# A change to a kernel

A Trainium2 kernel in raw Bass. Each change is traced through the code before it is run; then its result is given, and at the end why.

## The inputs

From the reference program:

~~~python
D_MODEL = 1024
BATCH = 1
SEQ = 512
DEPTH = 1
CHUNK = 64
Q_BLOCK = 128
PLE_DIM = 256
D_MIX = D_MODEL
D_ATTN = D_MIX // 2
D_CONV = D_MIX - D_ATTN
N_HEADS_A = 4
HEAD_DIM_V = D_ATTN // N_HEADS_A
HEAD_DIM_QK = HEAD_DIM_V // 2
CONV_WIDTH = 3
N_IN_PARTS = 8
D_IN = 4 * D_ATTN + 4 * D_CONV
EPS = 1e-6
SUBLN_EPS = 1e-5
N_META = 16
MLA_HEADS = 8
MLA_Q_RANK = 384
MLA_KV_RANK = 256
MLA_NOPE = 128
MLA_ROPE = 64
MLA_V = 128
ROPE_HALF = MLA_ROPE // 2
ROPE_THETA = 10000.0
GLA_HEADS = 4
GLA_DK = D_MODEL // 2
GLA_DV = D_MODEL
GLA_HK = GLA_DK // GLA_HEADS
GLA_HV = GLA_DV // GLA_HEADS
GLA_GATE_RANK = 16
GLA_TAU = 16.0
GLA_CHUNK = 16
PEER_HEADS = 8
PEER_NKEYS = 128
PEER_EXPERTS = PEER_NKEYS * PEER_NKEYS
PEER_QDIM = 256
PEER_HALF = PEER_QDIM // 2
PEER_TOPK = 16
PEER_BLOCK = 16
SPLITS = (MLA_Q_RANK, MLA_KV_RANK, MLA_ROPE, GLA_DK, GLA_DK, GLA_DV, GLA_GATE_RANK, GLA_DV, D_MODEL, D_MODEL)
_drawn_inputs = setup_inputs
def setup_inputs(seed=0):
    out = dict(first_inputs(seed))
    for name, value in second_inputs(seed + 1).items():
        if name != "x":
            out[name + "_2"] = value
    return out
def setup_inputs(seed=0):
    import zlib
    import numpy as np
    out = dict(_drawn_inputs(seed))
    spreads = {}
    factors = {'lambda_k1': 2.709,
     'lambda_q2': 2.903,
     'subln_gain': 3.712,
     'post_norm_gain': 2.822,
     'ple_norm_gain': 4.058,
     'norm_mix_2': 3.971,
     'mla_q_norm_2': 8.0,
     'mla_kv_norm_2': 8.0,
     'qn_nope_2': 8.0,
     'qn_pe_2': 8.0,
     'kn_nope_2': 8.0,
     'kn_pe_2': 8.0,
     'gla_b_a_2': 3.8,
     'gla_norm_2': 22.13,
     'norm_ffn_2': 25.768}
    for name, (base, spread) in spreads.items():
        noise = np.random.default_rng([zlib.crc32(name.encode()), seed]).standard_normal(out[name].shape)
        drawn = base * np.exp(spread * noise) if base else spread * noise
        out[name] = __import__('jax').numpy.asarray(drawn.astype(out[name].dtype))
    for name, factor in factors.items():
        out[name] = (out[name] * factor).astype(out[name].dtype)
    return out
~~~

## The kernel

This version passes the check below. Parts that the changes do not touch are left out, as marked.

~~~python
from contextlib import ExitStack
import numpy as np
import concourse.bass as bass
from concourse import mybir
F32 = mybir.dt.float32
BF16 = mybir.dt.bfloat16
F32R = mybir.dt.float32r
U32 = mybir.dt.uint32
ALU = mybir.AluOpType
ACT = mybir.ActivationFunctionType
AX_X = mybir.AxisListType.X
P = 128
D = 1024
KD = D // P
T = 512
TT = T // P
META = 16
TM = T + META
# ... lines 19 to 26 left out
ROPE = 64
SCALE_M = (128 + ROPE) ** -0.5
HG = 4
# ... lines 30 to 38 left out
HALF = 64
# ... lines 40 to 56 left out
for _name, _n in (("ident", P), ("ones", P), ("heads64", P), ("rot", P), ("iota", P), ("dist", T),
                  ("levels", 8 * P), ("reset", TM), ("cos", TM), ("sin", TM)):
# ... lines 59 to 61 left out
VEC = {}
_at = 0
for _name, _n in (("pre", 8), ("mix", 8), ("subln", 1), ("conv", 12), ("post", 8), ("ple", 8), ("qnorm", 3),
                  ("kvnorm", 2), ("qn", 1), ("kn", 1), ("qp", 1), ("kp", 1), ("ba", 4), ("gnorm", 2),
# ... lines 66 to 70 left out
WEIGHTS = ([(name, 8, 256, True) for name in FRONT]
           + [(f"wo{m}", 8, 256, True) for m in range(4)] + [("ple", 2, 1024, False)]
           + [(f"pg{m}", 8, 256, True) for m in range(4)]
# ... lines 74 to 80 stand in the diff
           + [(f"{g}{m}", 8, 256, True) for m in range(4) for g in ("tb", "ob")]
           + [(f"w2{m}", 8, 256, True) for m in range(4)] + [(f"pq{m}", 8, 256, True) for m in range(HP)])
WSLOT = 2048
PIECE = 512
NW = 4
NU = 2
WN = {w[0]: n for n, w in enumerate(WEIGHTS)}
WAT = {}
_at = 0
for _name, _k, _n, _ in WEIGHTS:
# ... lines 91 to 93 left out
UNITS_A = [(h, i) for h in range(HA) for i in range(TT)]
UNITS_M = [(h, i) for h in range(HM) for i in range(TT)]
# ... lines 96 to 107 stand in the diff
    jobs += [("S", 0), ("S", 1)]
    for u, (h, i) in enumerate(UNITS_A):
# ... lines 110 to 127 left out
    for n, name in enumerate(PARTS):
        jobs.append(({"qn": "uqn", "qp": "uqp", "kn": "kn"}[name[0:2]], int(name[2:])))
        if n == 0:
            jobs.append(("ss", "kpe"))
        if n >= 1:
            jobs.append(("ss", PARTS[n - 1]))
        if n == 1:
            jobs.append(("rot", "kpe"))
        if n >= 3 and PARTS[n - 3][0:2] == "qp":
            jobs.append(("rot", int(PARTS[n - 3][2:])))
# ... lines 138 to 140 left out
    for u, (h, i) in enumerate(UNITS_M):
# ... lines 142 to 145 left out
            jobs.append(("MS", u + 2))
        if u in SIDE_M:
# ... lines 148 to 154 stand in the diff
            jobs.append(("z", h + 1))
        jobs += [("lev", h, 4), ("lev", h, 5), ("oa", h), ("lev", h, 6), ("lev", h, 7), ("kd", h), ("st", h), ("go", h)]
    jobs.append(("gg", 0))
    jobs += [("ss", f"g{h}") for h in range(HG)]
    jobs += [("gg", h) for h in range(1, HG)]
# ... lines 160 to 188 left out
def build(nc, A):
    ctx = ExitStack()
    with ctx:
        def sb(name, shape, dt=F32):
            return ctx.enter_context(nc.sbuf_tensor(name, shape, dt))
        def sem(name):
            return ctx.enter_context(nc.semaphore(name))
# ... lines 196 to 199 left out
        wring, wparts = both("wring", [P, (NW + NU) * WSLOT])
# ... lines 201 to 210 left out
        def C(name, a=0, b=None):
            at, n = CONST[name]
            return cst[:, at + a:at + (n if b is None else b)]
        def V(name, i=0):
            at, _ = VEC[name]
            return vec[:, at + i:at + i + 1]
        def view(start, *dims):
            n = int(np.prod(dims))
            assert start + n <= AREA, (start, dims)
            flat = area[:, start:start + n]
            if len(dims) == 1:
                return flat
            if len(dims) == 2:
                return flat.rearrange("p (a b) -> p a b", a=dims[0])
            return flat.rearrange("p (a b c) -> p a b c", a=dims[0], b=dims[1])
        def blocks(start, width=T):
# ... lines 227 to 263 left out
        ckv = view(17024, 2, TM)
# ... lines 265 to 267 left out
        kp = sq_hi[:, 3 * TM:4 * TM]
        rot_tmp = view(19584, 1056)
        gq = sqbuf[:, 0:HG * T].rearrange("p (a b) -> p a b", a=HG)
        gk = view(21376, HG, TM)
        gv = view(15488, TT, 1024)
# ... lines 273 to 277 left out
        gaT = view(23488, TM)
# ... lines 279 to 291 left out
        at = 10240
# ... lines 293 to 315 left out
            flat2 = ap.bitcast(BF16).rearrange("p (z n) -> p z n", z=2)
            return [flat2[:, z, :].rearrange("p (a b) -> p a b", a=dims[0]) for z in range(2)]
        h_hl = halves(sqbuf[:, 0:KD * T], KD)
        def split_halves(hi, lo, *dims):
            return [ap.bitcast(BF16).rearrange("p (a b) -> p a b", a=dims[0]) for ap in (hi, lo)]
        u_raw = [wring[:, 4096:8192], view(16384, 4096)]
        u_raw3 = [r.rearrange("p (k n) -> p k n", k=KD) for r in u_raw]
        u_hl = [split_halves(wring[:, 8192:10240], wring[:, 0:2048], KD),
                split_halves(wring[:, 10240:12288], wring[:, 2048:4096], KD)]
        v_raw = [view(0, EG, D), view(4096, EG, D)]
        v_hl = [halves(view(8192, 4096), EG), halves(view(12288, 4096), EG)]
        gslot = [ones_at[:, 2048 * i:2048 * i + 2048].rearrange("p (n j t) -> p n j t", n=PIECES, j=EG)
                 for i in range(2)]
        coef = [rt[:, :, :].rearrange("p a b -> p (a b)")[:, 0:2048].rearrange("p (j t) -> p j t", j=EG),
# ... lines 330 to 332 left out
        wa2_sb = C("dist")[0:16, :]
# ... lines 334 to 348 left out
        query_up = sem("query_up")
# ... lines 350 to 367 left out
        stats_ready = sem("stats_ready")
        exp_done = sem("exp_done")
# ... lines 370 to 375 stand in the diff
        cumulated = sem("cumulated")
# ... lines 377 to 422 left out
        def flat(key):
            return pair(key).rearrange("p a b -> p (a b)")
        def when_filled(eng, key):
            eng.wait_ge(filled[JOB[key] % NPAIR], JOB[key] // NPAIR + 1)
        def when_emptied(eng, key):
            eng.wait_ge(emptied[JOB[key] % NPAIR], JOB[key] // NPAIR + 1)
        def fills(ins, key):
            ins.then_inc(filled[JOB[key] % NPAIR], 1)
        def empties(ins, key):
            ins.then_inc(emptied[JOB[key] % NPAIR], 1)
        def slot(ring, index, name):
            _, k, n, _ = WEIGHTS[WN[name]]
# ... lines 435 to 444 left out
        def norm_sq(name):
            k = NORM[name]
            return sqbuf if NORMS[k][2] else small_sq[k % 2]
# ... lines 448 to 452 left out
        def _(sp):
            sp.dma_start(vec[:, :], A["vecs"]).then_inc(first_consts, 16)
            sp.dma_start(cst[:, 0:2 * P], A["consts"][:, 0:2 * P]).then_inc(first_consts, 16)
            for m in range(4):
                sp.dma_start(resid[:, 2 * m:2 * m + 2, 0:T], A["xT"][:, 2 * m:2 * m + 2, :]).then_inc(x_first[m], 16)
                part = slice(512 * m, 512 * m + 512)
                sp.dma_start(wring[:, part], A["weights"][:, part]).then_inc(w_first[m], 16)
            for g, (name, k, n, _) in enumerate(WEIGHTS):
# ... lines 461 to 463 left out
                if before == "pg3":
                    for m in range(4):
# ... lines 466 to 471 stand in the diff
                sp.dma_start(wring[:, at:at + k * n],
# ... lines 473 to 488 left out
            def load_u(g):
                if g >= 2:
                    sp.wait_ge(u_split, g - 1)
                sp.dma_start(u_raw[g % 2], A["uT"][g, :, :]).then_inc(u_in[g % 2], 16)
# ... lines 493 to 550 left out
        def _(pe):
# ... lines 552 to 558 left out
            def pieces(width):
                return ((0, 0, HALF_M), (HALF_M, HALF_M, HALF_M)) if width == TM else ((0, 0, T),)
            def project(key, name, tiles, src, k_tiles, width=T):
# ... lines 562 to 565 left out
                base = MF.start if width == TM else 0
                for a, m in enumerate(tiles):
                    for at, src_at, n in pieces(width):
                        c = base + a * 512 + at
                        for k in range(k_tiles):
                            mm = pe.matmul(out[:, c:c + n], w[:, k, m * P:(m + 1) * P],
                                           src[:, k, src_at:src_at + n], start=(k == 0), stop=(k == k_tiles - 1))
# ... lines 573 to 576 left out
            def three(out, a_parts, b_parts, first, last):
                (a_up, a_low), (b_up, b_low) = a_parts, b_parts
                pe.matmul(out, a_up, b_up, start=first, stop=False)
                pe.matmul(out, a_up, b_low, start=False, stop=False)
# ... lines 581 to 587 stand in the diff
                out = flat(key)
# ... lines 589 to 601 stand in the diff
                claim(key)
                up, low = split_arrived(f"{key[0]}{key[1]}")
                for m in range(2):
                    d = slice(m * P, (m + 1) * P)
                    for n, k in enumerate(order):
                        if (key[1] == 0 if first is None else first) and m == 0 and n % 2 == 0:
                            pe.wait_ge(pair_split, 4 * turn + n // 2 + 1)
                        mm = three(pair(key)[:, m, :], (up[:, k, d], low[:, k, d]),
                                   (parts[0][:, k, :], parts[1][:, k, :]), n == 0, n == KD - 1)
                fills(mm, key)
            def tokens_h(key, tiles):
                name = f"{key[0]}{key[1]}"
                claim(key)
                up, low = split_arrived(name)
                for a, t in enumerate(tiles):
                    n = P if t < TT else META
                    for k in range(KD):
                        mm = three(flat(key)[0:n, a * 256:a * 256 + 256], h_parts(k, t * P, n),
                                   (up[:, k, :], low[:, k, :]), k == 0, k == KD - 1)
                fills(mm, key)
            def tokens(key, name, tiles, src, k_tiles, col0, width):
# ... lines 623 to 627 left out
                for t in tiles:
                    n = P if t < TT else META
                    t0 = META + t * P if t < TT else 0
                    for c in range(0, width, 512):
                        for k in range(k_tiles):
                            mm = pe.matmul(out[0:n, at:at + 512], src[:, k, t0:t0 + n],
# ... lines 634 to 640 stand in the diff
                sq = norm_sq(name)
                out = flat(key)
                base = MF.start if width == TM else 0
                for a, starts in enumerate(groups):
# ... lines 645 to 651 stand in the diff
                key = ("ss", name)
                if pairs[0] == 0:
                    claim(key)
                sq = norm_sq(name)[:, 0:KD * width].rearrange("p (k t) -> p k t", k=KD)
                for m in pairs:
                    pe.wait_ge(squares, 4 * BIG.index(name) + m + 1)
                    for k in (2 * m, 2 * m + 1):
                        for at, n in ((0, T), (T, META)) if width == TM else ((0, T),):
                            mm = pe.matmul(flat(key)[:, at:at + n], ones, sq[:, k, at:at + n],
# ... lines 661 to 663 left out
            ident, ones, heads64 = C("ident"), C("ones"), C("heads64")
# ... lines 665 to 667 left out
            fills(pe.matmul(flat(("lam",))[:, 0:2], ones, small[:, 0:2], start=True, stop=True), ("lam",))
            def first_query(m):
# ... lines 670 to 677 left out
                up, low = W_parts("q0")
# ... lines 679 to 685 left out
            def first_key():
                key = ("k", 0)
                claim(key)
                up, low = split_arrived("k0")
# ... lines 690 to 695 left out
            def first_value():
                key = ("v", 0)
                claim(key)
                up, low = split_arrived("v0")
# ... lines 700 to 767 left out
            def mix_out(m, a, ks):
# ... lines 769 to 771 left out
                up, low = split_arrived(f"wo{m}")
# ... lines 773 to 801 left out
            def latent_query(c, pairs):
# ... lines 803 to 805 left out
                up, low = split_arrived(f"cq{c}")
                for m in pairs:
                    pe.wait_ge(gained_low, 4 + m + 1)
                    for k in (2 * m, 2 * m + 1):
                        for a in range(2 - c):
                            d = slice(a * P, (a + 1) * P)
                            mm = three(pair(key)[:, a, :], (up[:, k, d], low[:, k, d]),
# ... lines 813 to 815 left out
            big_sums("mix", TM, (0, 1, 2))
            latent_query(0, (0,))
# ... lines 818 to 834 stand in the diff
                if kind == "qn":
                    if m == 0:
                        pe.wait_ge(normed, NORM["cq"] + 1)
                    project(("uqn", m), f"uqn{m // 2}", (2 * (m % 2), 2 * (m % 2) + 1), cq, 3)
                elif kind == "qp":
                    project(("uqp", m), "uqp", (2 * m, 2 * m + 1), cq, 3)
                else:
                    if m == 0:
                        pe.wait_ge(normed, NORM["ckv"] + 1)
                    project(("kn", m), "ukv0", (m,), ckv, 2, TM)
            def sum_part(name):
                kind = name[0:2]
                if kind == "qn":
                    sums(name, ones, [[0], [T]])
                elif kind == "qp":
                    sums(name, heads64, [[0], [T]])
                else:
                    sums(name, ones, [[0]], TM)
# ... lines 853 to 859 stand in the diff
                    rotate_key()
                if n >= 3 and PARTS[n - 3][0:2] == "qp":
                    m = int(PARTS[n - 3][2:])
                    claim(("rot", m))
                    pe.wait_ge(normed, NORM[f"qp{m}"] + 1)
                    for a in range(2):
                        mm = pe.matmul(pair(("rot", m))[:, a, :], C("rot"), qp[:, 2 * m + a, :], start=True, stop=True)
                    fills(mm, ("rot", m))
            sum_part(PARTS[-1])
            for t in range(TT + 1):
                tokens(("mv", t), "ukv1", (t,), ckv, 2, 0, 1024)
            def scores_m(u):
                h, i = UNITS_M[u]
                key = ("MS", u)
                claim(key)
# ... lines 875 to 880 stand in the diff
                for at, n in ((0, HALF_M), (HALF_M, HALF_M)) if nk == TM else ((0, nk),):
                    pe.matmul(out[:, at:at + n], qn[:, h, i * P:(i + 1) * P], kn[:, h, at:at + n], start=True, stop=False)
                    mm = pe.matmul(out[:, at:at + n], qp[r:r + 64, h // 2, i * P:(i + 1) * P], kp[r:r + 64, at:at + n],
                                   start=False, stop=True)
                fills(mm, key)
            def side_m(key):
                g = key[0]
                if g == "gq":
# ... lines 889 to 898 stand in the diff
                when_emptied(pe, ("MT", TT * h + TT - 1))
# ... lines 900 to 903 left out
                fills(pe.matmul(flat(key)[:, 0:T], mvm[0:META, h * P:(h + 1) * P], mptm[0:META, :],
# ... lines 905 to 907 left out
            for u, (h, i) in enumerate(UNITS_M):
# ... lines 909 to 912 left out
                for b in range(i + 1):
                    pe.transpose(flat(("MT", u))[:, b * P:(b + 1) * P],
                                 mp[:, u % 3, META + b * P:META + (b + 1) * P], ident)
                fills(pe.transpose(flat(("MT", u))[0:META, 512:640], mp[:, u % 3, 0:META], ident), ("MT", u))
# ... lines 917 to 938 left out
            def gate_quarter(h, q):
# ... lines 940 to 943 left out
                up, low = split_arrived(f"ta{h}") if q == 0 else W_parts(f"ta{h}")
                d = slice(m * P, (m + 1) * P)
                for k in range(4 * (q % 2), 4 * (q % 2) + 4):
                    mm = three(pair(key)[:, m, :], (up[:, k, d], low[:, k, d]), h_parts(k, 0, T), k == 0, k == KD - 1)
                if q == 3:
                    fills(mm, key)
            def output_quarter(h, q):
# ... lines 951 to 955 left out
                for k in range(4 * (q % 2), 4 * (q % 2) + 4):
                    mm = pe.matmul(pair(key)[:, m, :], W(f"oa{h}")[:, k, m * P:(m + 1) * P], ya[:, k, :],
# ... lines 958 to 966 stand in the diff
                key = ("kd", h)
# ... lines 968 to 971 left out
                fills(pe.transpose(flat(key)[0:META, 512:640], kl[0][:, T:TM], ident), key)
            def inside_chunks(h):
# ... lines 974 to 976 left out
                for e in range(2):
                    for c in range(TT):
                        pe.matmul(pair(key)[:, e, c * P:(c + 1) * P], gv[:, c, h * HV + e * P:h * HV + (e + 1) * P],
# ... lines 980 to 1033 left out
            def raw_query(h, pairs):
# ... lines 1035 to 1037 left out
                up, low = split_arrived(f"pq{h}")
# ... lines 1039 to 1076 left out
            def pre(g):
                pe.wait_ge(u_split, g + 1)
                for j in range(EG):
                    if g:
                        pe.wait_ge(gelu_done, EG * (g - 1) + j + 1)
                    hidden(ps[:, j, :], u_hl[g % 2], j).then_inc(pre_done, 1)
# ... lines 1083 to 1134 left out
        def _(act):
# ... lines 1136 to 1140 left out
            def copy_out(key, dst, src, func=ACT.Copy, scale=1.0):
                when_filled(act, key)
                empties(act.activation(dst, src, func, scale=scale), key)
            def square(name, dst, src):
                k = NORM[name]
                back = 1 if (NORMS[k][2] or NORMS[k - 1][2]) else 2
                if k >= back:
                    when_filled(act, ("ss", NORMS[k - back][0]))
                act.activation(dst, src, ACT.Square).then_inc(squared, 1)
# ... lines 1150 to 1159 left out
            def square_two(name, m, src, width=T):
# ... lines 1161 to 1163 left out
                dst = sqbuf[:, 0:KD * width].rearrange("p (k t) -> p k t", k=KD)[:, 2 * m:2 * m + 2, :]
                act.activation(dst, src, ACT.Square).then_inc(squares, 1)
# ... lines 1166 to 1180 left out
            act.activation(W_parts("k0")[0], W("k0"), ACT.Copy).then_inc(part_rounded, 1)
# ... lines 1182 to 1184 left out
            def round_h(turn, name, width):
                for k in range(KD):
# ... lines 1187 to 1190 left out
                    act.activation(h_upper[:, k, 0:width], normed_x[:, k, 0:width], ACT.Copy).then_inc(h_rounded_k, 1)
# ... lines 1192 to 1213 left out
            def round_pair(n, parts, k, src):
                act.wait_ge(pair_made, n + 1)
                act.activation(parts[0][:, k:k + 2, :], src[:, k:k + 2, :], ACT.Copy).then_inc(pair_rounded, 1)
# ... lines 1217 to 1264 left out
            for m in range(4):
                when_filled(act, ("ple", m))
                square_two("ple", m, pair(("ple", m)))
                copy_out(("ple", m), eT[:, 2 * m:2 * m + 2, :], pair(("ple", m)))
# ... lines 1269 to 1271 left out
            for m in range(4):
                copy_out(("pg", m), sgT[:, 2 * m:2 * m + 2, :], pair(("pg", m)), ACT.Sigmoid)
# ... lines 1274 to 1279 left out
            when_filled(act, ("ss", "mix"))
            when_emptied(act, ("cq", 0))
# ... lines 1282 to 1295 stand in the diff
                key = part_job(name)
                sq = norm_sq(name)
                when_filled(act, key)
                if name[0:2] == "kn":
                    square(name, sq[:, 0:TM], flat(key)[:, MF])
                else:
                    square(name, sq[:, 0:1024].rearrange("p (a b) -> p a b", a=2), pair(key))
# ... lines 1303 to 1307 left out
            for t in range(TT + 1):
                if t < TT:
                    copy_out(("mv", t), mv[:, t, :], flat(("mv", t)))
                else:
                    copy_out(("mv", t), mvm[0:META, :], flat(("mv", t))[0:META, :])
# ... lines 1313 to 1323 left out
            def copy_gv(g, t):
                key = ("gv", g, t)
                cols = slice(256 * g, 256 * g + 256)
                if t < TT:
                    copy_out(key, gv[:, t, cols], flat(key)[:, 0:256])
                else:
                    copy_out(key, gvm[0:META, cols], flat(key)[0:META, 0:256])
            exps_m(0)
            exps_m(1)
            for u, (h, i) in enumerate(UNITS_M):
# ... lines 1334 to 1337 left out
                act.activation(mptm[0:META, i * P:(i + 1) * P], flat(key)[0:META, 512:640], ACT.Copy)
                empties(act.activation(mpt[:, i, 0:i + 1, :], flat(key)[:, 0:(i + 1) * P].rearrange(
                    "p (b t) -> p b t", b=i + 1), ACT.Copy), key)
                if u in SIDE_M:
                    key = SIDE_M[u]
                    g, m = key[0:2]
# ... lines 1344 to 1354 stand in the diff
            def decay_terms(h):
                key = ("z", h)
# ... lines 1357 to 1362 left out
                act.activation(la, flat(key)[:, 0:TM], ACT.Identity, bias=V("ba", h))
                empties(act.activation(b, flat(key)[:, 0:TM], ACT.Abs, bias=V("ba", h)), key)
                when_emptied(act, key)
# ... lines 1366 to 1372 stand in the diff
            for h in range(HG):
                b = bc[h % 2]
# ... lines 1375 to 1414 left out
            def sigmoid(m):
                if m < 2:
                    act.wait_ge(pair_made, 8 + HG)
# ... lines 1418 to 1441 left out
            act.activation(h_hl[0], hs, ACT.Copy).then_inc(h_rounded, 1)
            def query(h):
# ... lines 1444 to 1447 left out
                if HP - 4 <= h < HP - 2:
                    name = f"pq{h + 2}"
                    act.wait_ge(w_in[WN[name] % NW], 16 * (WN[name] // NW + 1))
                    act.activation(W_parts(name)[0], W(name), ACT.Copy).then_inc(query_up, 1)
            def round_u(g):
# ... lines 1453 to 1457 left out
                act.activation(u_hl[g % 2][0], u_raw3[g % 2], ACT.Copy).then_inc(u_rounded, 1)
# ... lines 1459 to 1481 left out
            def round_v(g):
# ... lines 1483 to 1485 left out
                act.activation(v_hl[g % 2][0], v_raw[g % 2], ACT.Copy).then_inc(v_rounded, 1)
            def round_coefs(g):
                for j in range(EG):
                    act.wait_ge(coef_mult, EG * g + j + 1)
                    act.activation(c_hl[g % 2][0][:, j, :], coef[g % 2][:, j, :], ACT.Copy).then_inc(coef_rounded, 1)
# ... lines 1491 to 1503 left out
            act.activation(w_hi, entT[:, 2, :], ACT.Copy).then_inc(gates_rounded, 1)
# ... lines 1505 to 1530 left out
        def _(dve):
# ... lines 1532 to 1536 left out
            def inverse(name, width):
                dve.wait_ge(rooted, NORM[name] + 1)
                return rt[:, NORM[name] % 2, 0:width]
            def scale_by(dst, src, gain, r, last=None):
                ins = dve.scalar_tensor_tensor(dst, src, gain, r, ALU.mult, ALU.mult)
                if last:
                    ins.then_inc(normed, 1)
# ... lines 1544 to 1570 left out
            def split_norm(turn, name, gain, width, between={}):
# ... lines 1572 to 1576 left out
                for k in range(KD):
                    ins = dve.scalar_tensor_tensor(normed_x[:, k, 0:width], resid[:, k, 0:width], V(gain, k), r,
# ... lines 1579 to 1590 left out
            def stats_a(u):
# ... lines 1592 to 1596 left out
                for m in range(2):
                    ins = dve.scalar_tensor_tensor(probs[:, u % 3, m, 0:nk], C("dist", T - nk, T), -SLOPES[h] / SCALE_A,
# ... lines 1599 to 1619 left out
            def conv_part(m):
                for a in (2 * m, 2 * m + 1):
                    dst = mixin[:, 4 + a, :]
# ... lines 1623 to 1693 left out
            def scale_latent(c):
                r = rt[:, NORM["mix"] % 2, 0:T]
                when_filled(dve, ("cq", c))
                if c == 0:
                    ins = dve.tensor_tensor(cq[:, 0:2, :], pair(("cq", 0)), r.unsqueeze(1).to_broadcast([P, 2, T]),
                                            ALU.mult)
                else:
                    ins = dve.tensor_tensor(cq[:, 2, :], flat(("cq", 1))[:, 0:T], r, ALU.mult)
                empties(ins, ("cq", c))
            split_norm(1, "mix", "mix", TM, {3: lambda: scale_latent(0), 6: lambda: scale_latent(1)})
            when_emptied(dve, ("cq", 1))
            r = inverse("cq", T)
            for k in range(3):
                scale_by(cq[:, k, :], cq[:, k, :], V("qnorm", k), r, k == 2)
# ... lines 1708 to 1714 stand in the diff
                when_filled(dve, key)
                empties(dve.tensor_tensor(tmp, turned, sin, ALU.mult), key)
                link(dve.tensor_tensor(dst, dst, cos, ALU.mult))
                when_emptied(dve, key)
                dve.tensor_tensor(dst, dst, tmp, ALU.add).then_inc(roped, 1)
            def part(name):
# ... lines 1721 to 1723 left out
                if kind == "kn":
                    return kn[:, m, :], flat(key)[:, MF], r[:, 0:TM]
                return ((qn if kind == "qn" else qp)[:, 2 * m:2 * m + 2, :], pair(key),
                        r[:, 0:1024].rearrange("p (a b) -> p a b", a=2))
            def copy_part(name):
                dst, src, _ = part(name)
# ... lines 1730 to 1736 stand in the diff
                dst, _, r = part(name)
                inverse(name, TM)
                when_emptied(dve, part_job(name))
                scale_by(dst, dst, V(name[0:2]), r, True)
                if n >= 2 and PARTS[n - 2][0:2] == "qp":
                    b = int(PARTS[n - 2][2:])
                    rope(b + 1, ("rot", b), qp[:, 2 * b:2 * b + 2, :], pair(("rot", b)),
                         C("cos", META, TM).unsqueeze(1).to_broadcast([P, 2, T]),
                         C("sin", META, TM).unsqueeze(1).to_broadcast([P, 2, T]),
                         rot_tmp[:, 0:1024].rearrange("p (a b) -> p a b", a=2))
            def stats_m(u):
# ... lines 1748 to 1752 left out
                link(dve.memset(unit_scores(u)[0:CHUNK, META + nk - CHUNK:META + nk], NEG))
# ... lines 1754 to 1790 left out
            def cumulate(h):
# ... lines 1792 to 1794 left out
                dve.tensor_tensor_scan(b, C("reset"), la, 0.0, ALU.mult, ALU.add).then_inc(cumulated, 1)
# ... lines 1796 to 1803 left out
            for h in range(HG):
                for n in range(1, 8):
# ... lines 1806 to 1811 left out
                    dve.tensor_tensor(kl[n % 2][:, 0:T], gk[:, h, 0:T], wl[n % 2], ALU.mult).then_inc(level_qk, 1)
# ... lines 1813 to 1816 left out
                    if n == 5:
                        dve.wait_ge(decays, h + 1)
                        dve.tensor_tensor(qb, qb, gq[:, h, :], ALU.mult).then_inc(qb_ready, 1)
# ... lines 1820 to 1828 left out
                dve.tensor_tensor(kl[0], kl[0], gk[:, h, :], ALU.mult).then_inc(kd_ready, 1)
# ... lines 1830 to 1840 left out
                for c in range(1, TT):
                    ins = dve.scalar_tensor_tensor(state[:, c, :], state[:, c - 1, :], dec[:, c - 1:c],
# ... lines 1843 to 1850 left out
            dve.wait_ge(normed, NORM[f"g{HG - 1}"] + 1)
# ... lines 1852 to 1881 left out
            for k in range(KD):
                ins = dve.scalar_tensor_tensor(hs[:, k, :], xs[:, k, :], V("ffn", k), r, ALU.mult, ALU.mult)
# ... lines 1884 to 1912 left out
            for h in range(HP):
# ... lines 1914 to 1921 left out
                for lo, hi, at, n in ((0, 4, 0, TOPK), (4, TOPK, CA, 4)):
                    ins = dve.tensor_tensor(cand[:, :, at:at + (hi - lo) * n].rearrange("p t (a b) -> p t a b", b=n),
# ... lines 1924 to 1928 left out
                ins = dve.tensor_tensor(ent[:, :, 2, heads], best, best[:, :, 0:1].to_broadcast([P, TT, TOPK]),
# ... lines 1930 to 1955 left out
            for t in range(TT):
                e3 = ent[:, t, 2, :].rearrange("p (h k) -> p h k", h=HP)
                ins = dve.tensor_tensor(e3, e3, bsum[:, t, :].unsqueeze(2).to_broadcast([P, HP, TOPK]), ALU.mult)
# ... lines 1959 to 1974 left out
            def add_quad(n):
# ... lines 1976 to 1978 left out
                dst = stage[:, piece % 2, :].rearrange("p (j t) -> p t j", t=HALF)
# ... lines 1980 to 1983 left out
            def split_u(g, piece):
# ... lines 1985 to 1988 left out
                ins = dve.tensor_tensor(u_hl[g % 2][1][:, k, :], u_raw3[g % 2][:, k, :], u_hl[g % 2][0][:, k, :],
# ... lines 1990 to 2035 left out
        def _(pool):
            pool.wait_ge(first_consts, 32)
            def split_group(i):
                name = SPLIT[i]
                g = WN[name]
                _, k, n, _ = WEIGHTS[g]
# ... lines 2042 to 2044 left out
                up, low = W_parts(name)
# ... lines 2046 to 2054 left out
                for d in parts:
                    ins = nc.gpsimd.tensor_tensor(low[:, d, :], W(name)[:, d, :], up[:, d, :], ALU.subtract)
                ins.then_inc(weights_split, 1)
            def lower_first(i):
                name = SPLIT[i]
                up, low = W_parts(name)
                for m in range(4):
# ... lines 2062 to 2068 left out
                    ins = nc.gpsimd.tensor_tensor(low[:, k, :], W(name)[:, k, :], up[:, k, :], ALU.subtract)
# ... lines 2070 to 2083 left out
            def split_u(g):
                pool.wait_ge(u_rounded, g + 1)
                for k in range(KD):
                    ins = nc.gpsimd.tensor_tensor(u_hl[g % 2][1][:, k, :], u_raw3[g % 2][:, k, :],
# ... lines 2088 to 2102 left out
def tables():
    c = np.zeros((P, NCONST), np.float32)
    def put(name, m):
        at, n = CONST[name]
# ... lines 2107 to 2111 left out
    rot = np.zeros((P, P), np.float32)
    for m in range(P):
        low = m % ROPE < ROPE // 2
# ... lines 2115 to 2118 left out
    at = T - P + r[:, None]
# ... lines 2120 to 2136 left out
def kernel(**inputs):
# ... lines 2138 to 2147 left out
        at, n = VEC[name]
# ... lines 2149 to 2164 left out
    put("lam", np.stack([x["lambda_q1"][0], x["lambda_q2"][0], x["lambda_k1"][0], x["lambda_k2"][0]], 1))
    put("eps", np.full((P, 1), EPS, f))
    put("subeps", np.full((P, 1), SUBLN_EPS, f))
    w1, w2 = x["w_in"][0], x["w_in_2"][0]
    part = {}
    def cut(name, m, width=256):
        for n in range(m.shape[1] // width):
            part[f"{name}{n}"] = m[:, n * width:(n + 1) * width]
    for n, g in enumerate(("q", "k", "v", "za", "b", "c", "u", "zc")):
        cut(g, w1[:, n * 512:(n + 1) * 512])
    at = 0
    two = {}
    for g, n in (("cq", 384), ("ckv", 256), ("kpe", 64), ("gq", 512), ("gk", 512), ("gv", 1024), ("ga", 16),
                 ("gg", 1024), ("ta", 1024), ("tb", 1024)):
        two[g] = w2[:, at:at + n]
# ... lines 2180 to 2187 stand in the diff
    part["uqp"] = uq[:, :, 128:192].reshape(384, 512)
    ukv = x["mla_w_ukv_2"][0].reshape(256, HM, 256)
    part["ukv0"], part["ukv1"] = ukv[:, :, 0:128].reshape(256, 1024), ukv[:, :, 128:256].reshape(256, 1024)
    part["ple"] = x["w_ple_proj"][0]
    for g, m in (("wo", x["w_out"][0]), ("pg", x["w_ple_gate"][0]), ("gq", two["gq"]), ("gv", two["gv"]),
                 ("gg", two["gg"]), ("ta", two["ta"]), ("tb", two["tb"]), ("oa", x["w_o_mla_2"][0]),
                 ("ob", x["w_o_gla_2"][0]), ("w2", x["w_out_2"][0]), ("pq", x["peer_w_q_2"][0])):
        cut(g, m)
    weights = np.concatenate([part[n].reshape(k, P, c).transpose(1, 0, 2).reshape(P, k * c) for n, k, c, _ in WEIGHTS],
# ... lines 2197 to 2199 left out
    arrays = {
        "xT": feature_major(x["x"][0]), "metaT": feature_major(x["meta_2"]), "pT": feature_major(x["p"][0, 0]),
        "consts": tables(), "vecs": vecs, "weights": np.ascontiguousarray(weights),
        "wa2": x["gla_w_a2_2"][0], "keysT": np.ascontiguousarray(x["peer_keys_2"][0].transpose(2, 0, 1)),
        "uT": np.ascontiguousarray(u.transpose(1, 4, 3, 2, 0)).reshape(GROUPS, P, KD * EG * P),
        "vT": np.ascontiguousarray(v.transpose(1, 0, 2, 3)).reshape(GROUPS, P, EG * D),
# ... lines 2206 to 2219 left out
~~~

## The check

Each version is built for the chip and then run in the instruction-level simulator with its race detector on. The run must end, and the outputs must be finite and agree with the reference within bounds. A version can fail by a data race, a semaphore race, a deadlock, NaN or inf, wrong values, a read of memory that it has not written, or a refusal by the build. The simulator fills memory that was never written with NaN and refuses most reads of bytes that still belong to an earlier tile.

## Change 1, to the kernel above

~~~diff
--- before.py
+++ after.py
@@ -74,7 +74,7 @@
            + [("cq0", 8, 256, True), ("cq1", 8, 128, True), ("ckv0", 8, 128, True), ("ckv1", 8, 128, True),
               ("kpe0", 8, 128, True), ("uqn0", 3, 512, False), ("uqn1", 3, 512, False), ("uqp", 3, 512, False),
               ("ukv0", 2, 1024, False), ("ukv1", 2, 1024, False), ("gq0", 8, 256, True), ("gq1", 8, 256, True)]
-           + [(f"gk{h}", 8, 128, True) for h in range(HG)] + [("ga0", 8, 16, True)]
+           + [(f"gk{h}", 8, 128, True) for h in range(HG)]
            + [(f"gv{g}", 8, 256, True) for g in range(4)]
            + [(f"{g}{m}", 8, 256, g == "ta") for m in range(4) for g in ("ta", "oa")]
            + [(f"gg{m}", 8, 256, True) for m in range(4)]
@@ -96,12 +96,13 @@
 SIDE_A = {u: (name[:-1], int(name[-1]))
           for u, name in zip((0, 1, 2, 3, 4, 5, 6, 7, 8, 9, 11, 13, 15), FRONT[3:])}
 PARTS = [f"qn{m}" for m in range(4)] + [f"qp{m}" for m in range(2)] + [f"kn{h}" for h in range(HM)]
-SIDES = ([("gq", m, a) for m in (0, 1) for a in (0, 1)] + [("gk", h) for h in range(HG)] + [("ga", 0)]
-         + [("gv", g, t) for g in range(3) for t in range(TT + 1)])
+SIDES = ([("gq", m, a) for m in (0, 1) for a in (0, 1)] + [("gk", h) for h in range(HG)]
+         + [("gv", g, t) for g in range(3) for t in range(TT + 1)] + [("gv", 3, 0)])
 SIDE_M = dict(zip([u for u in range(len(UNITS_M)) if UNITS_M[u][1]], SIDES))
 assert len(SIDE_M) == len(SIDES)
 HALF_M = TM // 2
 MF = slice(T - HALF_M, T + HALF_M)
+EARLY, LATE = slice(0, ROPE), slice(P - ROPE, P)
 def psum_jobs():
     jobs = [("lam",), ("ss", "n1")]
     jobs += [("q", 0), ("k", 0), ("turn",), ("v", 0)]
@@ -148,7 +149,7 @@
             jobs.append(SIDE_M[u])
     jobs.append(("MO", HM - 1))
     jobs.append(("z", 0))
-    jobs += [("gv", 3, t) for t in range(TT + 1)]
+    jobs += [("gv", 3, t) for t in range(1, TT + 1)]
     for h in range(HG):
         jobs += [("lev", h, 0), ("ta", h)] + [("lev", h, n) for n in (1, 2, 3)]
         if h + 1 < HG:
@@ -370,6 +371,7 @@
         probs_ready = sem("probs_ready")
         x2_ready = sem("x2_ready")
         roped = sem("roped")
+        kp_doubled = sem("kp_doubled")
         neg_max = sem("neg_max")
         mprobs = sem("mprobs")
         zbias = sem("zbias")
@@ -466,6 +468,9 @@
                         sp.wait_ge(x2_ready, m + 1)
                         sp.dma_start(A["x2"][:, 2 * m:2 * m + 2, :], resid[:, 2 * m:2 * m + 2, 0:T]
                                      ).then_inc(x2_stored, 16)
+                if name == "gq1":
+                    sp.wait_ge(roped, 1)
+                    sp.dma_start(kp[EARLY, :], kp[LATE, :]).then_inc(kp_doubled, 16)
                 if before:
                     when_filled(sp, last_job(before))
                 at = (g % NW) * WSLOT
@@ -581,7 +586,7 @@
                 return pe.matmul(out, a_low, b_up, start=False, stop=last)
             def h_parts(k, a, n):
                 return h_upper[:, k, a:a + n], h_lower[:, k, a:a + n]
-            def project_h(key, width=T, rows=P, ready=None, meta_first=False, tiles=None):
+            def project_h(key, width=T, ready=None, tiles=None):
                 name = f"{key[0]}{key[1]}"
                 claim(key)
                 up, low = split_arrived(name)
@@ -589,13 +594,13 @@
                 if tiles is None:
                     tiles = range(max(1, WEIGHTS[WN[name]][2] // P))
                 for m in tiles:
-                    for at, n in ((0, T), (T, META)) if width == TM else ((0, T),):
+                    for at, _, n in pieces(width):
                         for k in range(KD):
                             if ready is not None and m == 0 and at == 0:
                                 pe.wait_ge(h_ready, ready + k + 1)
-                            d = slice(m * P, m * P + rows)
-                            c = (T if at == 0 else T - META) if meta_first else (m - tiles[0]) * 512 + at
-                            mm = three(out[0:rows, c:c + n], (up[:, k, d], low[:, k, d]),
+                            d = slice(m * P, (m + 1) * P)
+                            c = (m - tiles[0]) * 512 + at + (MF.start if width == TM else 0)
+                            mm = three(out[:, c:c + n], (up[:, k, d], low[:, k, d]),
                                        h_parts(k, at, n), k == 0, k == KD - 1)
                 fills(mm, key)
             def project_parts(key, parts, turn, order=range(KD), first=None):
@@ -634,7 +639,7 @@
                                            w[:, k, col0 + c:col0 + c + 512], start=(k == 0), stop=(k == k_tiles - 1))
                         at += 512
                 fills(mm, key)
-            def sums(name, ones, groups, width=T):
+            def sums(name, ones, groups, width=T, rows=slice(0, P)):
                 key = ("ss", name)
                 claim(key)
                 pe.wait_ge(squared, squared_count(name))
@@ -645,7 +650,7 @@
                     for at, src_at, w in pieces(width):
                         o = base + a * 512 + at
                         for n, c in enumerate(starts):
-                            mm = pe.matmul(out[:, o:o + w], ones, sq[:, c + src_at:c + src_at + w],
+                            mm = pe.matmul(out[:, o:o + w], ones[rows, :], sq[rows, c + src_at:c + src_at + w],
                                            start=(n == 0), stop=(n == len(starts) - 1))
                 fills(mm, key)
             def big_sums(name, width=T, pairs=range(4)):
@@ -818,17 +823,18 @@
             big_sums("mix", TM, (3,))
             latent_query(0, (1, 2, 3))
             latent_query(1, range(4))
-            project_h(("ckv", 0), TM, ready=KD, meta_first=True)
+            project_h(("ckv", 0), TM, ready=KD)
             sums("cq", ones, [[0, T, 2 * T]])
-            project_h(("ckv", 1), TM, meta_first=True)
-            project_h(("kpe", 0), TM, meta_first=True)
+            project_h(("ckv", 1), TM)
+            project_h(("kpe", 0), TM)
             sums("ckv", ones, [[0, TM]], TM)
             def rotate_key():
                 claim(("rot", "kpe"))
                 pe.wait_ge(normed, NORM["kpe"] + 1)
                 rotated = flat(("rot", "kpe"))[:, MF]
                 for at in (0, HALF_M):
-                    mm = pe.matmul(rotated[:, at:at + HALF_M], C("rot"), kp[:, at:at + HALF_M], start=True, stop=True)
+                    mm = pe.matmul(rotated[:, at:at + HALF_M], C("rot")[LATE, :], kp[LATE, at:at + HALF_M],
+                                   start=True, stop=True)
                 fills(mm, ("rot", "kpe"))
             def project_part(name):
                 kind, m = name[0:2], int(name[2:])
@@ -853,7 +859,7 @@
             for n, name in enumerate(PARTS):
                 project_part(name)
                 if n == 0:
-                    sums("kpe", heads64, [[0]], TM)
+                    sums("kpe", heads64, [[0]], TM, LATE)
                 if n >= 1:
                     sum_part(PARTS[n - 1])
                 if n == 1:
@@ -875,6 +881,7 @@
                 if u == 0:
                     pe.wait_ge(normed, NORM["kn7"] + 1)
                     pe.wait_ge(roped, 3)
+                    pe.wait_ge(kp_doubled, 16)
                 r = 64 * (h % 2)
                 out = unit_scores(u)
                 nk = META + (i + 1) * P
@@ -889,10 +896,8 @@
                     project_h(key, tiles=(key[2],))
                 elif g == "gk":
                     project_h(key, TM)
-                elif g == "gv":
+                else:
                     tokens_h(key, (key[2],))
-                else:
-                    project_h(key, TM, rows=16)
             def outputs_m(h):
                 key = ("MO", h)
                 claim(key)
@@ -958,9 +963,9 @@
                                    start=(k == 0), stop=(k == KD - 1))
                 if q == 3:
                     fills(mm, key)
-            when_emptied(pe, ("ga", 0))
+            when_emptied(pe, ("kpe", 0))
             decay_input(0)
-            for t in range(TT + 1):
+            for t in range(1, TT + 1):
                 tokens_h(("gv", 3, t), (t,))
             when_emptied(pe, ("gv", 3, TT))
             def decayed_keys(h):
@@ -1282,14 +1287,20 @@
             act.activation(sqbuf[:, 0:2 * T].rearrange("p (a b) -> p a b", a=2), cq[:, 0:2, :], ACT.Square)
             when_emptied(act, ("cq", 1))
             square("cq", sqbuf[:, 2 * T:3 * T], cq[:, 2, :])
-            copy_out(("ckv", 0), ckv[:, 0, :], flat(("ckv", 0))[:, T - META:2 * T])
+            def copy_tm(key, dst, rows=slice(0, P)):
+                when_filled(act, key)
+                act.activation(dst[rows, 0:META], flat(key)[rows, MF.start + T:MF.stop], ACT.Copy)
+                empties(act.activation(dst[rows, META:TM], flat(key)[rows, MF.start:MF.start + T], ACT.Copy), key)
+            copy_tm(("ckv", 0), ckv[:, 0, :])
             root("cq", T)
-            copy_out(("ckv", 1), ckv[:, 1, :], flat(("ckv", 1))[:, T - META:2 * T])
+            copy_tm(("ckv", 1), ckv[:, 1, :])
             when_emptied(act, ("ckv", 1))
             square("ckv", norm_sq("ckv")[:, 0:2 * TM].rearrange("p (k t) -> p k t", k=2), ckv)
-            copy_out(("kpe", 0), kp, flat(("kpe", 0))[:, T - META:2 * T])
+            when_filled(act, ("kpe", 0))
+            act.activation(gaT[0:16, :], flat(("kpe", 0))[0:16, MF], ACT.Copy)
+            copy_tm(("kpe", 0), kp, LATE)
             when_emptied(act, ("kpe", 0))
-            square("kpe", norm_sq("kpe")[:, 0:TM], kp)
+            square("kpe", norm_sq("kpe")[LATE, 0:TM], kp[LATE, :])
             root("ckv", TM)
             root("kpe", TM)
             def square_part(name):
@@ -1344,11 +1355,9 @@
                     if g == "gq":
                         copy_out(key, gq[:, 2 * m + key[2], :], flat(key)[:, 0:T], scale=HK ** -0.5)
                     elif g == "gk":
-                        copy_out(key, gk[:, m, :], flat(key)[:, 0:TM])
-                    elif g == "gv":
+                        copy_out(key, gk[:, m, :], flat(key)[:, MF])
+                    else:
                         copy_gv(*key[1:])
-                    else:
-                        copy_out(key, gaT[0:16, :], flat(key)[0:16, 0:TM])
                 if u + 2 < len(UNITS_M):
                     exps_m(u + 2)
             copy_m(HM - 1)
@@ -1366,7 +1375,7 @@
                 link(act.activation(b, b, ACT.Exp, scale=-1.0))
                 act.activation(b, b, ACT.Ln, bias=C("ones", 0, 1)).then_inc(zbias, 1)
             decay_terms(0)
-            for t in range(TT + 1):
+            for t in range(1, TT + 1):
                 copy_gv(3, t)
             def copy_go(h):
                 copy_out(("go", h), oT[:, 2 * h:2 * h + 2, :], pair(("go", h)))
@@ -1708,7 +1717,7 @@
             r = inverse("ckv", TM)
             for k in range(2):
                 scale_by(ckv[:, k, :], ckv[:, k, :], V("kvnorm", k), r, k == 1)
-            scale_by(kp, kp, V("kp"), inverse("kpe", TM), True)
+            scale_by(kp[LATE, :], kp[LATE, :], V("kp")[LATE, :], inverse("kpe", TM)[LATE, :], True)
             def rope(n, key, dst, turned, cos, sin, tmp):
                 if n:
                     dve.wait_ge(roped, n)
@@ -1730,7 +1739,8 @@
                 dve.wait_ge(squared, squared_count(name))
                 empties(dve.tensor_copy(dst, src), part_job(name))
             copy_part(PARTS[0])
-            rope(0, ("rot", "kpe"), kp, flat(("rot", "kpe"))[:, MF], C("cos"), C("sin"), rot_tmp[:, 0:TM])
+            rope(0, ("rot", "kpe"), kp[LATE, :], flat(("rot", "kpe"))[LATE, MF], C("cos")[LATE, :], C("sin")[LATE, :],
+                 rot_tmp[LATE, 0:TM])
             for n, name in enumerate(PARTS):
                 if n + 1 < len(PARTS):
                     copy_part(PARTS[n + 1])
@@ -2180,8 +2190,7 @@
         at += n
     part["cq0"], part["cq1"] = two["cq"][:, 0:256], two["cq"][:, 256:384]
     cut("ckv", two["ckv"], 128)
-    part["kpe0"] = np.concatenate([two["kpe"], two["kpe"]], 1)
-    part["ga0"] = two["ga"]
+    part["kpe0"] = np.concatenate([two["ga"], two["kpe"][:, 16:], two["kpe"]], 1)
     cut("gk", two["gk"], 128)
     uq = x["mla_w_uq_2"][0].reshape(384, HM, 192)
     cut("uqn", uq[:, :, 0:128].reshape(384, 1024), 512)
~~~

### Trace

1. Hunks in order.
- WEIGHTS loses `("ga0", 8, 16, True)`, so later indices fall by one.
- SIDES loses `("ga", 0)` and gains `("gv", 3, 0)`. EARLY is rows 0:64 and LATE is rows 64:128.
- The tail jobs `("gv", 3, t)` start at t=1.
- A new semaphore `kp_doubled` is added. SP gets `wait_ge(roped, 1)` and an SBUF copy `kp[EARLY]` <- `kp[LATE]` before the gq1 load.
- `project_h` writes wide results at columns from MF.start, and its `rows` and `meta_first` arguments go.
- `sums` takes `rows`. The ckv, kpe and rotate calls follow the new forms.
- PE waits `kp_doubled` at u == 0, and `when_emptied` moves from ga to kpe.
- ACT gains `copy_tm` and an early write of `gaT`. The gk copy reads MF.
- DVE scales and ropes only LATE.
- The host packs `kpe0` as ga, kpe[16:], kpe.

2. Job counts. SIDES is now 4 + 4 + 15 + 1 = 24. UNITS_M has 8 heads with 3 nonzero i each, so 24, and `assert len(SIDE_M) == len(SIDES)` holds. The first side is u=1 and the last is u=31, key ("gv",3,0). PE goes to `tokens_h(key, (key[2],))` and ACT to `copy_gv(*key[1:])`, which is copy_gv(3, 0). The tail loops on PE, ACT and in `psum_jobs` all run t = 1..4, so every key is filled and emptied once.

3. PSUM columns. HALF_M = 264 and MF = 248:776. `pieces(TM)` gives (0,0,264) and (264,264,264), so outputs are 248:512 and 512:776. Each piece stays in one bank, with its own start on k == 0. The old split `(0, T), (T, META)` shows that h holds tokens first and meta last. Hence meta lies at 760:776, which is `MF.start + T:MF.stop`, and tokens at 248:760. `copy_tm` puts meta in dst[0:16] and tokens in dst[16:528], the order the former `T - META:2 * T` read produced. `gk` and `gaT` read MF directly and stay token-first, as with the old 0:TM. For gq, width is T, so the column is (m - tiles[0])*512 as before.

4. The `ready` wait. Its condition is m == 0 and at == 0. The first piece walks all eight k, waiting up to KD + 8. The second piece follows on PE, so its h columns have also been signalled.

5. Does packing give the right values? The widths are 16 + 48 + 64 = 128. PSUM rows 0:16 carry ga, rows 16:64 are discarded, and rows 64:128 carry kpe. `gaT[0:16, :]` takes rows 0:16 and kp LATE takes 64:128.

6. Half-height operands. In `sums("kpe", heads64, [[0]], TM, LATE)` both operands start at partition 64 with K = 64, a legal row group. Output rows 0:64 receive zeros from the block matrix, so a root over all rows sees written, finite data with epsilon. `C("rot")[LATE, :]` with `kp[LATE, ...]` contracts the same 64 rows. The DVE operands of `scale_by` and `rope` all start at 64, so no instruction has two SBUF inputs in different quadrants, the hang case the Trainium skill describes under VectorE. No printed reader touches the EARLY rows of the kpe squares.

7. Who fills kp EARLY? Heads with h even use r = 0 and read kp[0:64], so the first reader is MS u=0. It follows `pe.wait_ge(kp_doubled, 16)`. The sole increment comes from one DMA, and the Trainium skill's DMA page says the full 16 means all data has landed. The source's last write is `dve.tensor_tensor(dst, dst, tmp, ALU.add).then_inc(roped, 1)`, and SP waits for 1. The old squares in that buffer were consumed earlier: ACT waits `when_filled(act, ("ss", "mix"))` before the kp copies, and the chain ACT, PE, DVE, SP carries this to the DMA.

8. Is the DMA legal on SP? A cast would need GpSimd, as the Trainium skill states. Source and destination are the same tensor `kp`. A float32r tile would count as a cast; but kp is a matmul partner of `C("rot")`, and `cst` is itself filled by plain `sp.dma_start`. That points to float32, though sq_hi's declaration is left out.

9. Could SP's new wait deadlock? After removal, order is uqp, ukv0, ukv1, gq0, gq1. roped reaches 1 after DVE's rope(0), which needs `rotate_key` at n == 1 on PE. That needs qn0 and qn1, both in uqn0, issued before gq1. DVE's rope(0) follows `copy_part(PARTS[0])`, and kpe's normalisation precedes it. Nothing there needs gq1 or a later weight. SP then continues, and MS waits on a DMA issued ahead of that load. No cycle appears.

10. gaT ordering. ACT writes gaT, then the two kp copies; `empties` is on the last. PE waits `when_emptied(pe, ("kpe", 0))` before `decay_input(0)`. ACT is strict FIFO, per the Trainium skill's ring of engine queues, and the later copy's completion covers the earlier one; `mptm` before `mpt` has the same shape with its increment on the second.

11. Is gaT's storage free earlier? `view(23488, TM)` is 23488:24016, previously written about u=11 (SIDES index 8). Printed neighbours: ckv 17024:18080, rot_tmp 19584:20640, gk 21376:23488, gv 15488:19584. None meets it. Anything rounded from `normed_x` is finished, because kpe's matmuls waited for all h_ready. The views on the omitted lines, small squares among them, cannot be checked.

12. Ring shift. Counting, 16 + 4 + 1 + 4 + 5 + 5 + 2 + 4 + 4 + 8 + 4 + 8 + 4 + 8 = 77 weights now, 78 before. Slots come from `g % NW`, and waits from `before` and WN, so loads follow. However `u_raw[0] = wring[:, 4096:8192]` is slots 2 and 3. Before, pq4 (74) and pq5 (75) lay there; now pq5 (74) and pq6 (75) do. Does the first uT load wait for pq6? `load_u` prints a wait only for g >= 2, and the lines between the weight loop and it are left out. A wait naming pq5 would give a race; one covering all queries would not. It stays open, without a printed fault.

13. gv3 at u=31. Its raw slot replaces gk3 (index 44 - 4 = 40), finished long before. Its rounded upper half replaces gv1's under NU = 2, whose last job ("gv",1,4) precedes. `split_arrived` guards the read, so no cycle.

14. Removed ga0 readers. The tuple in `part` is gone along with the job, the PE wait, and the copy. No printed line still names it.

15. Weighing: the printed lines close layout, rows, semaphores and job order. The riskiest new access is the even heads' read of kp[0:64], closed by `pe.wait_ge(kp_doubled, 16)`. What remains is the hidden wait before the first uT load and the unseen views around gaT. The forecast is a pass, with that reserve.

Verdict before the run: it passes the check (chance of passing: 64 in 100).

### Result

The version failed with a data race.

~~~text
RaceCondition: Single-core race (core 0)
WRITE(wring) without proper synchronization with prior op READ(wring) which is Activation instruction #492, but this WRITE is only synchronized with Activation instructions through #489. The current op is SDMA packets on HWDGE queue of SP (qSPDynamicHW) engines 0,1,2,3,4,5,6,7,8,9,10,11,12,13,14,15 (#98 on engine 0).
Prior Instruction I-14034 : ACT Activation wait:S[w_in3]>=304 out=[dt.float32r@wring_parts_set+10240:[[12288, 128], [1, 2048]]] in=[dt.float32@wring_set+6144:[[12288, 128], [1, 2048]], 0, 1, 0] func=ActivationFunctionType.Copy  update:S[query_up]++1
Current Instruction I-232 :  SP DMACopy wait:S[filled0]>=76 out=[dt.float32@wring_set+4096:[[12288, 128], [1, 4096]]] in=[dt.float32@in_uT_dram_set:[[4096, 128], [1, 4096]]] queue=qSPDynamicHW mode=Copy oob_is_err=True cce_op=AluOpType.bypass single_packet=False ant_dge_precooked=True  update:S[u_in0]+=16
~~~

## Trying a fix

Step 12 found it: ACT #492 waits w_in3>=304, hence weight 75, pq6; the write at 4096 spans slots 2 and 3, while the waits before the load likely cover only up to pq5. The repair rotates the u buffers with pq4..pq7, swapping the rounded slots 4 and 5 too, since SPLIT's parity also flipped.

~~~diff
--- before.py
+++ after.py
@@ -320,8 +320,8 @@
         def split_halves(hi, lo, *dims):
             return [ap.bitcast(BF16).rearrange("p (a b) -> p a b", a=dims[0]) for ap in (hi, lo)]
-        u_raw = [wring[:, 4096:8192], view(16384, 4096)]
+        u_raw = [wring[:, 2048:6144], view(16384, 4096)]
         u_raw3 = [r.rearrange("p (k n) -> p k n", k=KD) for r in u_raw]
-        u_hl = [split_halves(wring[:, 8192:10240], wring[:, 0:2048], KD),
-                split_halves(wring[:, 10240:12288], wring[:, 2048:4096], KD)]
+        u_hl = [split_halves(wring[:, 10240:12288], wring[:, 6144:8192], KD),
+                split_halves(wring[:, 8192:10240], wring[:, 0:2048], KD)]
         v_raw = [view(0, EG, D), view(4096, EG, D)]
         v_hl = [halves(view(8192, 4096), EG), halves(view(12288, 4096), EG)]
~~~

The first u load now covers slots 1 and 2, which hold pq4 and pq5, so its old wait should suffice again. The halves of u take over pq6's and pq7's slots as before, and the five ranges still tile wring without overlap. Left-out users of fixed wring ranges are a small risk. One job fewer also shifts the later PSUM pairs, which could reveal a second fault. A pass is likelier. Chance of passing: 77 in 100.

The patched version passed the check.

The pass confirms that moving the u buffers with the shifted weights cures the fault; the patched version was not run on a chip. No order is added, and neither the early load nor any part of the change is given up. The try guessed at left-out lines for the wait on `pq5` and for `SPLIT`'s old parity. The swap of the upper halves was not tested alone. The other place is `load_u`, where a wait for `pq6`'s last job would order the load after that weight's readers. That was not run, and the rounded halves of u would then still have to be checked against the slots of `pq7`, which are now 0:2048 and, by the flipped parity, 8192:10240.

## Why change 1 failed

The rule is the message's: a write must be ordered after the earlier read of the same bytes. Before the change the fixed range 4096:8192 held `pq4` and `pq5`, which the early wait covered; only that match of weights to slots protected `pq6`. By the Trainium skill's DMA page a DMA's semaphore wait happens on the issuing sequencer. The message shows that the load is synchronized with ACT only through #489, and the rounding of `pq6` is #492, so on a chip `uT` could replace `pq6` before it is rounded (not run).

The trace in hindsight. Step 12 found the place and then left it open. Its count of 77 and "now pq5 (74) and pq6 (75) do" hold, but step 15 ranked the `kp` read above it.

What it left unchecked is the pairing in the printed `u_hl` lines. In the passing kernel the lower halves took 0:2048 and 2048:4096, the slots of `pq6` and `pq7`, while `u_raw[0]` took those of `pq4` and `pq5`. That layout suggests a first load meant to start before the last two weights are finished. The printed `query`, which rounds `f"pq{h + 2}"` on ACT, is the late reader.

A shift of one slot breaks exactly that, so the forecast should have leaned to a race. The patched version restores the pairing and leaves the waits alone. Step 10's "ring of engine queues" is loose wording: the skill says that ACT's queue is strict FIFO. Steps 2, 3 and 5 hold.

To carry over. When an entry enters or leaves a list whose index picks a ring slot, recompute the slots of the entries after it and compare them with every view that names ring offsets as constants, the first early load above all.
